# A change to a kernel

A Trainium2 kernel in Tile. Each change is traced through the code before it is run; then its result is given, and at the end why.

## The inputs

From the reference program:

~~~python
D_MODEL = 1024
BATCH = 1
SEQ = 2048
DEPTH = 1
D_MIX = D_MODEL
GLA_HEADS = 4
GLA_DV = (D_MIX // 2) // GLA_HEADS
GLA_DK = GLA_DV // 2
GLA_LOWRANK = 16
GLA_TAU = 16.0
GLA_CHUNK = 16
ATT_HEADS = 8
ATT_HD = (D_MIX - GLA_HEADS * GLA_DV) // ATT_HEADS
DILATIONS = ((128, 1), (512, 4), (2048, 16))
ATT_BLOCK = 128
N_GROUPS = 4
EXPERTS_PER_GROUP = 8
N_EXPERTS = N_GROUPS * EXPERTS_PER_GROUP
TOP_K = 2
D_FF_EXPERT = 512
MOE_BLOCK = 128
EPS = 1e-6
GLA_QK = GLA_HEADS * GLA_DK
GLA_V = GLA_HEADS * GLA_DV
ATT_W = ATT_HEADS * ATT_HD
IN_SIZES = (GLA_QK, GLA_QK, GLA_V, GLA_V, GLA_LOWRANK, ATT_W, ATT_W, ATT_W)
IN_SPLITS = tuple(sum(IN_SIZES[:i + 1]) for i in range(len(IN_SIZES) - 1))
IN_COLS = sum(IN_SIZES)
kernel_name = 'hymba_gla_dilated_hmoe'
_drawn_inputs = setup_inputs
def setup_inputs(seed: int = 0) -> dict:
    key = jax.random.key(seed)
    ks = jax.random.split(key, 17)
    nrm = jax.random.normal
    f = jnp.float32
    return {
        'x': nrm(ks[0], (BATCH, SEQ, D_MODEL), f),
        'norm1_g': 1.0 + 0.02 * nrm(ks[1], (DEPTH, D_MODEL), f),
        'w_in': nrm(ks[2], (DEPTH, D_MODEL, IN_COLS), f) * D_MODEL ** -0.5,
        'gla_gate_w2': nrm(ks[3], (DEPTH, GLA_LOWRANK, GLA_QK), f) * GLA_LOWRANK ** -0.5,
        'gla_gate_b': 0.1 * nrm(ks[4], (DEPTH, GLA_QK), f),
        'gla_norm_g': 1.0 + 0.02 * nrm(ks[5], (DEPTH, GLA_DV), f),
        'w_out': nrm(ks[6], (DEPTH, D_MIX, D_MODEL), f) * D_MIX ** -0.5,
        'norm2_g': 1.0 + 0.02 * nrm(ks[7], (DEPTH, D_MODEL), f),
        'router_group_w': nrm(ks[8], (DEPTH, D_MODEL, N_GROUPS), f) * D_MODEL ** -0.5,
        'router_group_b': 0.01 * nrm(ks[9], (DEPTH, N_GROUPS), f),
        'router_expert_w': nrm(ks[10], (DEPTH, D_MODEL, N_EXPERTS), f) * D_MODEL ** -0.5,
        'router_expert_b': 0.01 * nrm(ks[11], (DEPTH, N_EXPERTS), f),
        'expert_w1': nrm(ks[12], (DEPTH, N_EXPERTS, D_MODEL, D_FF_EXPERT), f) * D_MODEL ** -0.5,
        'expert_w3': nrm(ks[13], (DEPTH, N_EXPERTS, D_MODEL, D_FF_EXPERT), f) * D_MODEL ** -0.5,
        'expert_w2': nrm(ks[14], (DEPTH, N_EXPERTS, D_FF_EXPERT, D_MODEL), f) * D_FF_EXPERT ** -0.5,
        'final_norm_g': 1.0 + 0.02 * nrm(ks[15], (D_MODEL,), f),
    }
def setup_inputs(seed=0):
    import zlib
    import numpy as np
    out = dict(_drawn_inputs(seed))
    spreads = {}
    factors = {'gla_norm_g': 2.705,
     'router_group_b': 15.344,
     'router_expert_b': 3.781,
     'final_norm_g': 8.177,
     'norm2_g': 2.737}
    for name, (base, spread) in spreads.items():
        noise = np.random.default_rng([zlib.crc32(name.encode()), seed]).standard_normal(out[name].shape)
        drawn = base * np.exp(spread * noise) if base else spread * noise
        out[name] = jnp.asarray(drawn.astype(out[name].dtype))
    for name, factor in factors.items():
        out[name] = (out[name] * factor).astype(out[name].dtype)
    return out
~~~

## The kernel

This version passes the check below. Parts that the changes do not touch are left out, as marked.

~~~python
from contextlib import ExitStack
from functools import partial
from itertools import chain
import concourse.bass as bass
import concourse.tile as tile
from concourse import mybir
F32 = mybir.dt.float32
F32R = mybir.dt.float32r
BF = mybir.dt.bfloat16
I32 = mybir.dt.int32
AF = mybir.ActivationFunctionType
OP = mybir.AluOpType
AX = mybir.AxisListType
PSUM = bass.MemoryType.PSUM
T = 2048
D = 1024
KD = D // 128
NT = T // 128
EPS = 1e-6
SLOTS = 160
# ... lines 21 to 27 stand in the diff
    for w in main:
        if w is None:
            units -= 1
            if units == 0:
                return
            continue
        owed += w * share
        while owed > 0:
            got = next(fill, 0)
            if got == 0:
                return
            owed -= got or 0
def drain(*steps):
    for _ in chain(*steps):
        pass
class Layer:
    def __init__(self, tc, a, scratch):
        self.tc, self.nc, self.a = tc, tc.nc, a
        s = scratch
        self.gqT = s("gqT", (256, T))
        self.gkT = s("gkT", (256, T))
        self.aqs, self.akh, self.akl = (s(n, (1024, T)) for n in ("aqs", "akh", "akl"))
        self.gv = s("gv", (T, 512))
        self.gs = s("gs", (T, 512))
        self.av = s("av", (4, T, 128))
        self.la_d = s("la_d", (T, 256))
        self.hp = s("hp", (T, D))
        self.og = s("og", (T, 512))
        self.stat = s("stat", (4, 192, 128))
        self.fac = s("fac", (4, 3, 2 * T))
        self.oT = s("oT", (512, T))
# ... lines 59 to 65 stand in the diff
    def pool(self, st, name, bufs, **k):
        return st.enter_context(self.tc.tile_pool(name=name, bufs=bufs, reuse_waits="tile", **k))
    def consts(self, pool):
        nc = self.nc
        self.ident = pool.tile([128, 128], F32, name="ident")
        nc.sync.dma_start(self.ident, self.a["c_ident"])
        self.mhalf = pool.tile([128, 1], F32, name="mhalf")
# ... lines 73 to 80 stand in the diff
        self.cpool = pool
    def late_consts(self):
        nc, pool = self.nc, self.cpool
        for k, shape in (("tri16", (128, 128)), ("gmask", (128, 5, 64)), ("kcol", (128, 2))):
            t = pool.tile(list(shape), F32, name=k)
            nc.sync.dma_start(t if len(shape) == 2 else t.rearrange("p a b -> p (a b)"), self.a["c_" + k])
            setattr(self, k, t)
        self.kcol, self.gcol = self.kcol[:, 0:1], self.kcol[:, 1:2]
    def blanks(self):
        nc = self.nc
        zero = self.cpool.tile([128, 64], F32, name="zero")
        nc.gpsimd.memset(zero, 0.0)
        sts = [nc.gpsimd.dma_start(self.table.rearrange("(p r) c -> p (r c)", p=128), self.a["c_table"].rearrange("(p r) c -> p (r c)", p=128))]
        for t in (self.n2, self.acc):
            sts.append(nc.gpsimd.dma_start(t[T:T + 128, :].rearrange("p (a c) -> p a c", c=64), zero.unsqueeze(1).broadcast_to((128, D // 64, 64))))
        sts.append(nc.gpsimd.dma_start(self.acc[T + 128].rearrange("(p c) -> p c", c=64), zero[0:D // 64]))
        for st in sts:
            self.behind(st, self.powed, "the first tiles come first")
    def behind(self, later, earlier, reason):
        self.tc.add_manual_dep(later.ins, earlier.ins.name, mybir.DependencyInfo(mybir.DependencyClass.NoSync, mybir.DependencyReason.SCHED_ONLY), reason=reason)
    def rstd(self, out, ss, scale, eps):
        nc = self.nc
        nc.vector.tensor_scalar(out, ss, scale, eps, OP.mult, OP.add)
        self.powed = nc.gpsimd.tensor_tensor(out, out, self.mhalf.broadcast_to(out.shape) if out.shape[1] != 1 else self.mhalf, OP.pow)
    def front(self):
        tc, nc, a = self.tc, self.nc, self.a
        with ExitStack() as st:
            pool = partial(self.pool, st)
            keep = pool("a_keep", 1)
            np_ = pool("a_n", 2)
            xp = pool("a_x", 3)
            wp = pool("a_w", 2)
            sp = pool("a_st", 3)
            mps = pool("a_mps", 3, space=PSUM)
            ps1 = self.ps1 = self.pool(self.glast, "g_ps1", 3, space=PSUM, side="right")
            g1 = keep.tile([128, D], F32, name="g1")
            nc.scalar.dma_start(g1, a["norm1_g"].broadcast_to((128, D)))
            nh, nl = {}, {}
            def norm_tile(i):
# ... lines 120 to 123 left out
                x = xp.tile([128, D], F32, name="x")
# ... lines 125 to 127 left out
                self.rstd(ss, ss, 1.0 / D, EPS)
                nc.vector.scalar_tensor_tensor(x, x, ss, g1, op0=OP.mult, op1=OP.mult)
                for u in range(2):
# ... lines 131 to 135 left out
                    nc.vector.tensor_tensor(l, tp, h.bitcast(F32), OP.subtract)
                    yield 0.45
            def split_w(c0, n, hi, lo):
                src = a["w_in"][0].rearrange("(k p) c -> p k c", p=128)
                for u in range(2):
# ... lines 141 to 144 left out
                    nc.vector.tensor_tensor(lo[:, ks], raw, hi[:, ks].bitcast(F32), OP.subtract)
# ... lines 146 to 150 left out
            def dmajor(w, q, dst, row0):
                hi, lo = w
                for m in range(2):
# ... lines 154 to 162 left out
                    if dst in ("aq", "ak"):
# ... lines 164 to 169 left out
                        nc.vector.tensor_tensor(v(ol), p, v(oh).bitcast(F32), OP.subtract)
# ... lines 171 to 211 left out
            def lowrank(q):
# ... lines 213 to 224 left out
                for t2 in range(2):
# ... lines 226 to 235 left out
                    nc.vector.scalar_tensor_tensor(u, u, 0.0, e, op0=OP.min, op1=OP.subtract)
# ... lines 237 to 255 left out
            def att_cols(h, after):
# ... lines 257 to 266 left out
                for n, q in enumerate(qs):
                    yield from dmajor(wq, q, "aq", 256)
                    yield from dmajor(wk, q, "ak", 256)
                    if after:
# ... lines 271 to 281 left out
            first = gla_cols(0)
            weave(first, chain(*(norm_tile(i) for i in range(4, 8))), 0.4)
            self.blanks()
            drain(first)
# ... lines 286 to 293 left out
    def gla(self, st):
# ... lines 295 to 302 left out
        ac = keep.tile([128, 2, 4, 64], F32, name="acc")
# ... lines 304 to 315 left out
            V = io.tile([128, 2, 512], F32, name="V")
# ... lines 317 to 320 left out
        def unit(n, lt, ql, kl, V, gs):
            nc.vector.tensor_scalar(lt, lt, -640.0, None, OP.max)
            gp = ps1.tile([128, 4, 128], F32, name="t")
            for p in range(2):
                for c in range(2):
                    nc.tensor.matmul(gp[:, 2 * p + c, :], lt[:, c, p * 128:(p + 1) * 128], self.tri16, start=True, stop=True, skip_group_check=True)
            G = ew.tile([128, 512], F32, name="G", bufs=1)
            nc.scalar.copy(G, gp.rearrange("p c t -> p (c t)"))
            Gc = G.rearrange("p (c t) -> p c t", t=128)
            yield 1.5
            d = ew.tile([128, 512], F32, name="d")
            nc.vector.tensor_tensor(d.rearrange("p (c t) -> p c t", t=128), Gc[:, :, 127:128].broadcast_to((128, 4, 128)), Gc, OP.subtract)
            nc.scalar.activation(d, d, AF.Exp)
            e = ew.tile([128, 512], F32, name="f")
            nc.scalar.activation(e, G, AF.Exp)
# ... lines 336 to 343 left out
            def products(s, kx, qx):
                if s % 2 == 0:
                    box.append(lps.tile([128, 2, 2, 4, 64], F32, name="lev"))
# ... lines 347 to 358 left out
                if s < 5:
                    m = self.gmask[:, s, :].bitcast(I32).unsqueeze(1).unsqueeze(1).broadcast_to((128, 2, 4, 64))
# ... lines 361 to 363 left out
            Gb = G.rearrange("p (m l) -> p m l", l=4)
            b = ew.tile([128, 512], F32, name="d")
            nc.vector.tensor_tensor(b.rearrange("p (m l) -> p m l", l=4), Gb, Gb[:, :, 1:2].broadcast_to((128, 128, 4)), OP.subtract)
# ... lines 367 to 372 left out
            last = (kh, b)
# ... lines 374 to 379 left out
            for s, l in enumerate((4, 8, 16, 32, 64)):
                f = ew.tile([128, 512], F32, name="f")
                two = lambda t: t.rearrange("p (m two l) -> p m two l", two=2, l=l)
                fv, gv, qv, kv = two(f), two(G), two(ql), two(kl)
                ref = gv[:, :, 0, l - 1:l].broadcast_to((128, 256 // l, l))
                nc.vector.tensor_tensor(fv[:, :, 0, :], ref, gv[:, :, 0, :], OP.subtract)
                nc.vector.tensor_tensor(fv[:, :, 1, :], gv[:, :, 1, :], ref, OP.subtract)
                nc.scalar.activation(f, f, AF.Exp)
                X = ew.tile([128, 512], F32, name="X", bufs=3)
                Xv = two(X)
                products(s, *last)
                nc.vector.tensor_tensor(Xv[:, :, 0, :], kv[:, :, 0, :], fv[:, :, 0, :], OP.mult)
                nc.vector.tensor_tensor(Xv[:, :, 1, :], qv[:, :, 1, :], fv[:, :, 1, :], OP.mult)
                last = (X, X)
                yield 3.0
            products(5, *last)
# ... lines 396 to 398 left out
            for c in range(2):
# ... lines 400 to 409 left out
                if i < NT - 1:
# ... lines 411 to 437 left out
        for n in range(8):
            cur = nxt
            u = unit(n, *cur)
            for s, w in enumerate(u):
# ... lines 442 to 447 left out
    def att(self, gla, left):
# ... lines 449 to 454 left out
        KH, KL, QS = (keep.tile([128, 2, T], F32, name=x) for x in ("kh", "kl", "qs"))
        out = self.out_gla(opools, fps)
        next(out)
        V, OU, stat = {}, {}, {}
# ... lines 459 to 484 left out
        def qcols(br, blk):
# ... lines 486 to 490 left out
            return slice(blk, T, 16)
        def score(p, br, blk):
            if (br, blk) == (0, 0):
                stat[p] = pools["on"].tile([128, 3, 2, 2, 16], F32, name="st", bufs=2)
# ... lines 495 to 517 left out
        def weigh(p, br, blk, kbs, PT):
            g, b4 = divmod(blk, 4)
            if blk == 0:
                OU[p, br] = pools["on"].tile([128, T], F32, name=f"o{br}", bufs=2)
            if b4 == 0:
                po[0] = pools["ops"].tile([128, 4, 128], F32, name="po")
            for x, kb in enumerate(kbs):
                for h in range(2):
                    hs = slice(64 * h, 64 * h + 64)
                    self.last = nc.tensor.matmul(po[0][hs, b4, :], (V[p, br, 0][:, kb, hs] if br else V[p, kb // 8][:, kb % 8, hs]), PT[:, h, x, :], start=b4 == 0 and x == 0,
# ... lines 528 to 554 left out
        def shares(p):
# ... lines 556 to 563 left out
            for b in range(3):
                nc.vector.tensor_tensor(as_(f[lo, b], b), as_(mn[lo], b), tok(nd[lo], b), OP.subtract)
# ... lines 566 to 575 left out
        def combine(p, n, eng):
            c = slice(n * 512, (n + 1) * 512)
            fb = pools["sm"].tile([128, 3, 512], F32, name="fb", bufs=2)
            for h in range(2):
                nc.sync.dma_start(fb[64 * h:64 * h + 64], self.fac[p][:, h * T + n * 512:h * T + n * 512 + 512].unsqueeze(0).broadcast_to((64, 3, 512)))
# ... lines 581 to 585 left out
        def steps():
            units = [(p, br, blk) for p in range(4) for br, half in ((0, 0), (2, 0), (1, 0), (0, 1))
                     for blk in (range(16) if br else range(8 * half, 8 * half + 8))]
            late = {}
# ... lines 590 to 593 left out
            for i in range(N + 3):
                u = units[i] if i < N else None
                if u:
                    p, br, blk = u
                    one.append(score(*u))
                    if p < 3:
                        for v in {(1, 3): [(2,)], (0, 11): [(0, 0)], (0, 12): [(1,)]}.get((br, blk), ()):
                            load_v(p + 1, *v)
                        for c in {(1, 15): ((0, 512), (512, 896)), (0, 11): ((896, 1408),), (0, 15): ((1408, T),)}.get((br, blk), ()):
# ... lines 603 to 605 left out
                    if (br, blk) == (0, 15) and p < 3:
                        sh = shares(p)
                        late[i + 2] = lambda p=p: sums(p)
                        for t in (16, 17, 19):
                            late[i + t] = lambda sh=sh: next(sh, None)
                        for n in range(4):
                            late[i + 24 + 2 * n] = lambda p=p, n=n: combine(p, n, nc.gpsimd)
                if one and (len(one) > 2 or not u):
                    two.append(turn(*one.pop(0)))
                if two and (len(two) > 1 or not u):
                    weigh(*two.pop(0))
                if i in late:
                    late.pop(i)()
# ... lines 619 to 631 left out
        def tail():
            parts = iter(range(0, T, 512))
            for n, w in enumerate(gla):
# ... lines 635 to 646 left out
        for n, bufs in (("on", 1), ("sm", 1)):
            pools[n] = self.pool(right, "t_" + n, bufs, side="right")
        for n, bufs in (("masks", 1), ("v", 1), ("wk", 3)):
# ... lines 650 to 657 left out
    def out_gla(self, pools, fps):
# ... lines 659 to 662 left out
        def placed(k, ins):
            if k == 0 and self.last:
                self.behind(ins, self.last, "kept for where attention leaves the tensor engine idle")
# ... lines 666 to 669 left out
        def turn(og):
# ... lines 671 to 676 left out
            nc.vector.tensor_tensor(ol, t, oh.bitcast(F32), OP.subtract)
            return oh, ol
        cur, og = turn(load(0)), load(1)
        yield 0.45
        for i in range(NT):
            rows = slice(i * 128, (i + 1) * 128)
            oh, ol = cur
            xs = []
            for f in range(2):
                xs.append(io.tile([128, 512], F32, name="xr", bufs=4))
                nc.sync.dma_start(xs[f], a["x"][0, rows, f * 512:(f + 1) * 512])
            for f in range(2):
# ... lines 689 to 699 left out
                if f == 0 and i + 1 < NT:
                    cur, og = turn(og), load(i + 2) if i + 2 < NT else None
                    yield 0.45
            yield None
    def split_wout(self, keep, half, raws):
        nc = self.nc
        hi = keep.tile([128, 4, D], F32R, name="woh")
        lo = keep.tile([128, 4, D], F32R, name="wol")
        for n in range(8):
# ... lines 709 to 712 left out
            nc.vector.tensor_tensor(lo[:, k, c], raw, hi[:, k, c].bitcast(F32), OP.subtract)
        return hi, lo
    def mid(self, st):
# ... lines 716 to 725 left out
        g2 = keep.tile([128, D], F32, name="g2")
        nc.sync.dma_start(g2, a["norm2_g"].broadcast_to((128, D)))
# ... lines 728 to 734 left out
        rc = keep.tile([128, SLOTS + 32 + 16 + 32], F32, name="rc")
# ... lines 736 to 743 left out
        nc.vector.tensor_copy(tokm, rc[:, SLOTS + 48:].rearrange("p (t c) -> p t c", c=2))
        islot = keep.tile([128, SLOTS], BF, name="islot")
        nc.vector.tensor_copy(islot, rc[:, 0:SLOTS])
        nc.vector.tensor_copy(self.tok, rc[:, SLOTS + 32:SLOTS + 48])
        consts = rc[:, 0:32], islot, rc[:, SLOTS:SLOTS + 32], rc[:, SLOTS + 32:SLOTS + 48], tokm, tri, one
        def load(i):
# ... lines 750 to 752 left out
            h = io.tile([128, D], F32, name="h")
            self.loads.append(nc.sync.dma_start(h, self.hp[rows, :]))
            return ot, h
        def split(ot, h):
# ... lines 757 to 759 left out
            nc.vector.tensor_tensor(ol, ot, oh.bitcast(F32), OP.subtract)
            return oh, ol, h
        def project(i, between, oh, ol, h):
            rows = slice(i * 128, (i + 1) * 128)
            ss = wk.tile([128, 2], F32, name="ss")
            n2 = wk.tile([128, D], F32, name="n2")
            for f in range(2):
# ... lines 767 to 774 left out
                if f == 0:
                    between()
                    nc.vector.tensor_scalar(ss[:, 0:1], ss[:, 0:1], 1.0 / D, EPS, OP.mult, OP.add)
            nc.sync.dma_start(self.acc[rows, :], h)
            nc.vector.scalar_tensor_tensor(ss[:, 1:2], ss[:, 1:2], 1.0 / D, ss[:, 0:1], op0=OP.mult, op1=OP.add)
# ... lines 780 to 794 left out
        def logits(i, n):
            j, u0 = divmod(i, 2)
            b, at = divmod(i, 4)
            if at == 0:
                lg[b] = rt.tile([128, 4, NR], F32, name="lg")
# ... lines 800 to 819 left out
        raw = load(0)
        cur, raw = split(*raw), load(1)
        n2 = None
        def rank(i):
            nonlocal cum, ids
            for _ in range(4):
                if scatters and i < NT:
                    scatters.pop(0)()
            j, late = divmod(i - 3, 2)
            if i == NT:
                logits(i - 2, 1)
            if i >= 3 and late == 0 and j < NT // 2:
                logits(*((2 * j, 2) if i < NT else (2 * j + 1, 1)))
                if j % 2:
                    cum, ids, more = self.route(rt, sps, lg[j // 2], 2 * j - 2, 4, cum, ids, *consts)
                    scatters.extend(more)
        for i in range(NT + 2):
            yield
            if i == 2:
                rt = self.pool(st, "m_rt", 2, side="right")
            if i < NT:
                nxt, raw = (split(*raw) if i + 1 < NT else None), (load(i + 2) if i + 2 < NT else None)
                prev, n2 = n2, project(i, partial(rank, i), *cur)
                cur = nxt
# ... lines 844 to 848 left out
        self.behind(nc.scalar.activation(self.warm, self.mhalf, AF.Silu), self.exped, "the experts' function comes in before they start")
        G = [self.e_in.tile([128, D], F32, name="G", bufs=2) for _ in range(2)]
        R = self.e_in.tile([64, D], F32, name="R")
        self.first = {e: (G[e], R[32 * e:32 * e + 32], 32 * e) for e in range(2)}
        idx = rt.tile([128, 3], I32, name="idx", bufs=1)
        for p, c in ((128, slice(0, 2)), (64, slice(2, 3))):
            v = ids[0:p, 2 * c.start:2 * c.stop].rearrange("p (u c) -> p u c", c=2)
            nc.vector.scalar_tensor_tensor(idx[0:p, c], v[:, :, 0], float(T), v[:, :, 1], op0=OP.add, op1=OP.add)
        for t, x in ((R, idx[0:64, 2:3]), (G[0], idx[:, 0:1]), (G[1], idx[:, 1:2])):
            g = nc.gpsimd.indirect_dma_start(out=t, out_offset=None, in_=self.n2, in_offset=bass.IndirectOffsetOnAxis(ap=x, axis=0))
        for f in scatters:
            self.behind(f(), g, "the first experts' tokens come before the table")
        self.overflow(rt, sps, cum, one)
    def route(self, rt, sps, lg, t0, B, cum, ids, iota, islot, ebase, tokid, tokm, tri, one):
        nc = self.nc
        BIG = 1.0e30
        V = nc.vector
        tl = lambda n, *s, dt=F32: rt.tile([128, *s], dt, name=f"{n}{B}", bufs=1)
# ... lines 867 to 869 left out
        def first_max(x, n, name):
# ... lines 871 to 873 left out
            V.tensor_tensor(oh, x, bc(m, n), OP.is_equal)
# ... lines 875 to 877 left out
            V.tensor_tensor(oh, oh, bc(f, n), OP.is_equal)
# ... lines 879 to 882 left out
        V.tensor_tensor(ge, g, bc(gm, 4), OP.subtract)
        nc.scalar.activation(ge, ge, AF.Exp)
        gp = tl("gp", B)
        V.tensor_reduce(gp, ge, AX.X, OP.add)
        V.reciprocal(gp, gp)
# ... lines 888 to 897 left out
        V.tensor_tensor(d, v2, v1, OP.subtract)
# ... lines 899 to 902 left out
        V.tensor_tensor(gate[:, :, 0], p1, gp, OP.mult)
# ... lines 904 to 906 left out
        cums = rt.tile([128, B, 32], BF, name="cum", bufs=2)
# ... lines 908 to 921 left out
        for b in range(B):
            for e in range(2):
                oh = rt.tile([128, SLOTS], BF, name="oh", bufs=4)
                V.tensor_scalar(oh, islot, x[:, b, e:e + 1], None, OP.is_equal)
                for o, c, t in ((128, 0, pr[:, 128 + 2 * e:130 + 2 * e]), (32, 128, pr[32 * e:32 * e + 32, 132:134])):
                    nc.tensor.matmul(t, oh[:, c:c + o], tokm[:, t0 + b], start=False, stop=b == B - 1, skip_group_check=True)
        now = rt.tile([128, 6], F32, name="ids", bufs=2)
# ... lines 929 to 935 left out
        V.tensor_tensor(R, pb, ebase.unsqueeze(1).broadcast_to((128, B, 32)), OP.add)
        sl = tl("sl", 2, B)
        si = rt.tile([128, 2, B], I32, name=f"si{B}", bufs=2)
        for k, M in enumerate((M1, M2)):
            V.tensor_tensor(M, M, R, OP.mult)
            V.tensor_reduce(sl[:, k], M, AX.X, OP.add)
        V.tensor_copy(si, sl)
        ent = rt.tile([128, B, 2, 2], I32, name=f"ent{B}", bufs=2)
        for b in range(B):
            V.tensor_copy(ent[:, b, :, 0], tokid[:, t0 + b:t0 + b + 1].broadcast_to((128, 2)))
        V.tensor_copy(ent[:, :, :, 1].bitcast(F32), gate)
        V.tensor_copy(self.late[:, t0:t0 + B], goh[:, :, 3])
        def scatter(b, k):
            st = nc.gpsimd.indirect_dma_start(out=self.table, out_offset=bass.IndirectOffsetOnAxis(ap=si[:, k, b:b + 1], axis=0),
                                              in_=ent[:, b, k, :], in_offset=None)
            for other in self.entries:
                self.tc.declare_no_dep(st.ins, other.ins, reason="every entry has a row of its own")
            self.entries.append(st)
            return st
        return cum, now, [partial(scatter, b, k) for b in range(B) for k in range(2)]
    def overflow(self, rt, sps, cum, one):
        nc = self.nc
        V = nc.vector
        pc = sps.tile([128, 32], F32, name="sm")
        nc.tensor.matmul(pc, one, cum, start=True, stop=True)
        x = rt.tile([128, 32], F32, name="ox")
        V.tensor_scalar(x, pc, float(127 - SLOTS), 0.0, OP.add, OP.max)
        xi = rt.tile([128, 32], I32, name="oxi")
        V.tensor_copy(xi, x)
        V.tensor_scalar(xi, xi, 7, None, OP.arith_shift_right)
        V.tensor_copy(x, xi)
        end = rt.tile([128, 32], F32, name="oe")
        z = rt.tile([128, 32], F32, name="oz")
        V.memset(z, 0.0)
# ... lines 970 to 987 stand in the diff
        late, tok = self.late, wk.tile([128, NT], F32, name="pk", bufs=1)
        V.tensor_copy(tok, self.tok)
        tri, one = (wk.tile([128, 128], F32, name="p" + n, bufs=1) for n in "to")
        nc.sync.dma_start(tri, self.a["c_stri"])
        V.memset(one, 1.0)
        ps = sps.tile([128, 2, NT], F32, name="r")
        nc.tensor.matmul(ps[:, 0], tri, late, start=True, stop=False, skip_group_check=True)
        nc.tensor.matmul(ps[:, 1], one, late, start=False, stop=True, skip_group_check=True)
        before, end, pos, x = (wk.tile([128, NT], F32, name="p" + n, bufs=1) for n in "bepx")
        V.memset(x, 0.0)
        V.tensor_tensor_scan(end, ps[:, 1], x, 0.0, OP.add, OP.add)
        V.tensor_tensor(before, end, ps[:, 1], OP.subtract)
        V.tensor_tensor(before, before, ps[:, 0], OP.add)
        V.tensor_scalar(x, tok, -1.0, float(T - 1), OP.mult, OP.add)
        V.tensor_tensor(x, x, late, OP.mult)
        V.tensor_tensor(x, x, tok, OP.add)
        V.tensor_tensor(pos, x, before, OP.subtract)
        V.tensor_copy(self.pos, pos)
        V.tensor_scalar(self.pos, self.pos, 7, None, OP.arith_shift_right)
        V.tensor_copy(x, self.pos)
        V.tensor_scalar(pos, pos, 16.0, None, OP.mult)
# ... lines 1009 to 1019 stand in the diff
        self.rp = self.pool(self.moest, "e_raw", 6, side="right")
        self.firstst = ExitStack()
        self.e_in = self.pool(self.firstst, "e_in", 1, side="right")
    def moe(self):
        tc, nc, a = self.tc, self.nc, self.a
        with self.moest as st:
            pool = partial(self.pool, st)
            rp = self.rp
            keep = pool("e_keep", 1)
            fg = keep.tile([128, D], F32, name="fg")
            wp = pool("e_w", 5)
            gp = pool("e_g", 2)
            mm = pool("e_mm", 4, space=PSUM)
            tps = pool("e_tps", 1, space=PSUM)
            rps = pool("e_rps", 2, space=PSUM)
            acc4 = self.acc.rearrange("t (g c) -> (t g) c", g=4)
            table = self.table.rearrange("(e r) c -> r e c", e=NE)
            itA = keep.tile([128, NE, 2], I32, name="it")
            irA = keep.tile([128, NE, 2], I32, name="ir")
            i4A = keep.tile([128, NE], I32, name="i4")
            def entries(es):
                ld = [nc.sync.dma_start(itA[:, es], table[0:128, es])]
                for g in range(4):
                    ld.append(nc.sync.dma_start(irA[32 * g:32 * g + 32, es], table[128:160, es]))
                for l in ld:
                    for st in self.entries:
                        tc.add_manual_dep(l.ins, st.ins.name, mybir.DependencyInfo(mybir.DependencyClass.Sync, mybir.DependencyReason.DATA),
                                          reason="the whole table is read")
                f4 = gp.tile([128, NE], F32, name="f4", bufs=1)
                nc.vector.tensor_copy(f4[:, es], irA[:, es, 0])
                nc.vector.tensor_scalar(f4[:, es], f4[:, es], 4.0, self.gcol, OP.mult, OP.add)
                nc.vector.tensor_copy(i4A[:, es], f4[:, es])
            places = keep.tile([128, NT], I32, name="places")
            soon = keep.tile([128, NT], I32, name="soon")
            def order():
                nc.sync.dma_start(fg, a["final_norm_g"].unsqueeze(0).broadcast_to((128, D)))
                free = self.order(gp, rps)
                sts = []
                for b in range(NT):
                    st = nc.gpsimd.indirect_dma_start(out=self.perm, out_offset=bass.IndirectOffsetOnAxis(ap=self.pos[:, b:b + 1], axis=0),
                                                      in_=self.tok[:, b:b + 1], in_offset=None)
                    for other in sts:
                        tc.declare_no_dep(st.ins, other.ins, reason="every token has a row of its own")
                    sts.append(st)
                l = nc.sync.dma_start(places, self.perm.rearrange("(p j) c -> p (j c)", p=128))
                for st in sts:
                    tc.add_manual_dep(l.ins, st.ins.name, mybir.DependencyInfo(mybir.DependencyClass.Sync, mybir.DependencyReason.DATA),
                                      reason="the whole table is read")
                x = gp.tile([128, NT], F32, name="pf", bufs=1)
                nc.vector.tensor_scalar(x, places, float(-T - 128), None, OP.add)
                nc.vector.tensor_tensor(x, x, free, OP.mult)
                nc.vector.tensor_scalar(soon, x, float(T + 128), None, OP.add)
            adds, takes, gives = [], [], []
            def take(j, x):
                at = (soon if j < NB else places)[:, j:j + 1]
                t = nc.gpsimd.indirect_dma_start(out=x, out_offset=None, in_=self.acc, in_offset=bass.IndirectOffsetOnAxis(ap=at, axis=0))
                if j < NB:
                    for other in adds:
# ... lines 1078 to 1091 stand in the diff
                    g = nc.gpsimd.indirect_dma_start(out=a["out"][0], out_offset=bass.IndirectOffsetOnAxis(ap=at, axis=0), in_=x, in_offset=None)
                    if isinstance(j, int):
                        for other in gives:
                            tc.declare_no_dep(g.ins, other.ins, reason="every token is in one block")
                        gives.append(g)
            def pairs(js):
                out = []
                for n in range(0, len(js), 2):
                    raw = rp.tile([128, 2, D], F32, name="raw")
                    out.append([take(j, raw[:, u]) for u, j in enumerate(js[n:n + 2])])
                return out
            def added(st, e):
                if e is not None and e >= 24:
                    for other in takes:
                        tc.declare_no_dep(st.ins, other.ins, reason="no tokens of the last group")
                    adds.append(st)
            def weights(e, after={}):
                parts = []
                for name, kk, n in (("expert_w1", 8, 512), ("expert_w3", 8, 512), ("expert_w2", 4, 1024)):
                    w = a[name][0, e] if isinstance(e, int) else a[name][0, bass.ds(e, 1)].rearrange("o k n -> (o k) n")
                    w = w.rearrange("(k p) n -> p k n", p=128)
                    for half in range(2):
                        ks = slice(half * kk // 2, (half + 1) * kk // 2)
                        parts.append((w[:, ks, :], kk // 2, n))
                out = []
                for part, (src, kk, n) in enumerate(parts[i] for i in (0, 2, 1, 3, 4, 5)):
                    raw = rp.tile([128, kk, n], F32, name="raw")
                    ld = nc.sync.dma_start(raw, src)
                    if isinstance(e, int) and e == 0:
                        self.behind(ld, self.loads[3 + 2 * part], "the loads of the tiles before the experts come first")
                    hi = wp.tile([128, kk, n], F32R, name="hi")
                    lo = wp.tile([128, kk, n], F32R, name="lo")
                    split = nc.scalar.copy(hi, raw), nc.vector.tensor_tensor(lo, raw, hi.bitcast(F32), OP.subtract)
                    if part in after:
                        for later, earlier in after[part]:
                            self.behind(split[later], earlier, "what the tensor engine waits for comes first")
                    out.append((raw, hi, lo))
                w1a, w3a, w1b, w3b, w2a, w2b = out
                return (w1a, w1b), (w3a, w3b), (w2a, w2b)
            def gather(e):
                G = gp.tile([128, D], F32, name="G", bufs=3)
                nc.gpsimd.indirect_dma_start(out=G, out_offset=None, in_=self.n2,
                                             in_offset=bass.IndirectOffsetOnAxis(ap=itA[:, e, 0:1], axis=0))
                R = gp.tile([32, D], F32, name="R")
                nc.gpsimd.indirect_dma_start(out=R, out_offset=None, in_=self.n2,
                                             in_offset=bass.IndirectOffsetOnAxis(ap=irA[0:32, e, 0:1], axis=0))
                return G, R
            def turn(G, R, at=0):
                tp = tps.tile([128, KD, 128], F32, name="tp")
                for k in range(KD):
                    nc.tensor.transpose(tp[:, k, :], G[:, k * 128:(k + 1) * 128], self.ident)
                nh = gp.tile([128, KD, 128], F32R, name="nh")
                nl = gp.tile([128, KD, 128], F32R, name="nl")
                self.turned = nc.scalar.copy(nh, tp), nc.vector.tensor_tensor(nl, tp, nh.bitcast(F32), OP.subtract)
# ... lines 1146 to 1150 left out
                nr = gp.tile([128, KD, 32], F32, name="nr")
                nc.vector.tensor_copy(nr, tr)
                return nh, nl, nr
            def up(w, x):
                nh, nl, nr = x
                ps = []
                for m in range(2):
                    p = mm.tile([128, 512], F32, name="mm")
                    ps.append(p)
# ... lines 1160 to 1175 left out
                h = gp.tile([128, 512], F32, name="h")
# ... lines 1177 to 1179 left out
                if nr is not None:
                    hr = gp.tile([128, 256], F32, name="hr")
# ... lines 1182 to 1184 left out
            def across(h, hr):
# ... lines 1186 to 1188 left out
                hh = gp.tile([128, 4, 128], F32R, name="hh")
                hl = gp.tile([128, 4, 128], F32R, name="hl")
                self.crossed = nc.scalar.copy(hh, tp), nc.vector.tensor_tensor(hl, tp, hh.bitcast(F32), OP.subtract)
                ht = None
                if hr is not None:
# ... lines 1194 to 1196 left out
                    ht = gp.tile([128, 2, 2, 32], F32, name="ht")
                    nc.vector.tensor_copy(ht, tr.rearrange("p c (u s) -> p u c s", u=2))
                return hh, hl, ht
            def down(w2, x, it, irs, e=None):
                hh, hl, ht = x
                y = yp.tile([128, D], F32, name="y", bufs=2)
                gate = it[:, 1:2].bitcast(F32)
# ... lines 1204 to 1215 left out
                added(nc.gpsimd.indirect_dma_start(out=self.acc, out_offset=bass.IndirectOffsetOnAxis(ap=it[:, 0:1], axis=0),
                                                   in_=y, in_offset=None, compute_op=OP.add), e)
                if ht is not None:
                    ir, i4 = irs
                    pr = rps.tile([128, 256], F32, name="r")
                    for k in range(4):
                        raw = w2[k // 2][0]
                        for g in range(4):
                            nc.tensor.matmul(pr[32 * g:32 * g + 32], ht[:, k // 2, k % 2, :], raw[:, k % 2, g * 256:g * 256 + 256],
                                             start=k == 0, stop=k == 3, skip_group_check=True, tile_position=(0, 32 * g))
                    yr = yp.tile([128, 256], F32, name="yr", bufs=2)
                    nc.vector.tensor_scalar(yr, pr, ir[:, 1:2].bitcast(F32), None, OP.mult)
                    added(nc.gpsimd.indirect_dma_start(out=acc4, out_offset=bass.IndirectOffsetOnAxis(ap=i4, axis=0),
                                                       in_=yr, in_offset=None, compute_op=OP.add), e)
            G = self.first
            x = turn(*G.pop(0))
            entries(slice(0, NE))
            held = {0: lambda: {p: list(enumerate(self.turned))[p < 4:] for p in range(2, 6)},
                    1: lambda: {p: list(enumerate(self.crossed))[p < 2:] for p in range(1, 6)}}
            for e in range(NE):
                w1, w3, w2 = weights(e, held.get(e, lambda: {})())
                if e + 2 < NE:
                    G[e + 2] = gather(e + 2)
                h = across(*up((w1, w3), x))
                if e + 1 < NE:
                    x = turn(*G.pop(e + 1))
                    for t, c in zip(self.turned, self.crossed):
                        self.behind(t, c, "what the tensor engine waits for comes first")
                if e == 0:
                    self.firstst.close()
                    yp = pool("e_y", 1)
                down(w2, h, itA[:, e], (irA[:, e], i4A[:, e:e + 1]), e)
                if e == 1:
# ... lines 1249 to 1260 stand in the diff
                nc.scalar.dma_start(it, self.table[bass.ds(r, 128)])
                gx = gp.tile([128, D], F32, name="G", bufs=3)
                nc.gpsimd.indirect_dma_start(out=gx, out_offset=None, in_=self.n2,
                                             in_offset=bass.IndirectOffsetOnAxis(ap=it[:, 0:1], axis=0))
# ... lines 1265 to 1279 stand in the diff
    i = np.arange(128)
    c["ident"] = np.eye(128)
    c["tri16"] = (i[:, None] <= i[None, :]) / 16.0
    j, q = i[:, None] % 64, np.arange(64)[None, :]
    gm = [(j // 4 == q // 4) & (j <= q)]
    for l in (4, 8, 16, 32):
        gm.append((q // l == j // l + 1) & (j // l % 2 == 0))
    c["gmask"] = np.stack(gm, 1)
    am = []
    for pos in (4 * (i % 32) + i // 32, i, i):
        qp, kp = i[:, None], pos[None, :]
        am.append(np.where(np.concatenate([kp >= qp, kp <= qp], 1), 0.0, -1.0e30))
    c["amask"] = np.stack(am, 1)
    tok = np.arange(16) * 128 + i[:, None]
    row = lambda v: v + 0 * i[:, None]
    c["rconst"] = np.concatenate([row(np.arange(SLOTS)), row(np.arange(32) * STRIDE), tok,
                                  np.stack([tok - T - i[:, None], row(i[:, None] + np.zeros(16))], 2).reshape(128, 32)], 1)
    c["kcol"] = np.stack([i, i // 32], 1)
    c["stri"] = i[:, None] < i[None, :]
    tab = np.zeros((NE * STRIDE, 2), np.int32)
    tab[:, 0] = T + np.arange(NE * STRIDE) % STRIDE % 128
    return {"table": tab} | {k: np.ascontiguousarray(v.reshape(128, -1), dtype=np.float32) for k, v in c.items()}
def build(tc, a, scratch, start=None, stop=None):
    L = Layer(tc, a, scratch)
    with tc.tile_pool(name="consts", bufs=1) as cp:
        L.consts(cp)
        L.glast = ExitStack()
        gla = iter(())
        if start in (None, "front"):
            gla = L.front()
        if stop == "front":
            drain(gla)
            L.glast.close()
            return
        left = ExitStack()
        if start in (None, "front", "att"):
            right, last = L.att(gla, left)
        else:
            right, last = ExitStack(), lambda n: None
# ... lines 1319 to 1321 left out
        if stop == "att":
            for n in range(1, 4):
                last(n)
# ... lines 1325 to 1327 left out
        for i, _ in enumerate(L.mids):
            if i < 3:
                last(i + 1)
# ... lines 1331 to 1339 left out
def kernel(**inputs):
# ... lines 1341 to 1347 left out
    a["out"] = nc.dram_tensor("out", (1, T, D), F32, kind="ExternalOutput").ap()
# ... lines 1349 to 1354 left out
~~~

## The check

Each version is built for the chip and then run in the instruction-level simulator with its race detector on. The run must end, and the outputs must be finite and agree with the reference within bounds. A version can fail by a data race, a semaphore race, a deadlock, NaN or inf, wrong values, a read of memory that it has not written, or a refusal by the build. The simulator fills memory that was never written with NaN and refuses most reads of bytes that still belong to an earlier tile. Tile gives a tile its slot at its first write; tiles of one tag take their slots in the order in which the code first writes them, while other ready work may be reordered; a deadlock over slots is found when the kernel is built.

## Change 1, to the kernel above

~~~diff
--- before.py
+++ after.py
@@ -21,7 +21,7 @@
 SHARES = (2.2, 1.4, 0.8)
 NE = 32
 STRIDE = SLOTS + 128 * ((T - SLOTS + 127) // 128)
-NB = 11
+NB = (T - 8 * SLOTS // 2) // 128
 COL = dict(gq=0, gk=256, gv=512, gr=1024, glr=1536, aq=1552, ak=2064, av=2576)
 def weave(main, fill, share, units=0):
     owed = 0.0
@@ -59,7 +59,7 @@
         self.n2 = s("n2", (T + 128, D))
         self.acc = s("acc", (T + 129, D))
         self.table = s("table", (NE * STRIDE, 2), I32)
-        self.ovl = s("ovl", (128, 2), I32)
+        self.ovl = s("ovl", (128, 3), I32)
         self.perm = s("perm", (T, 1), I32)
         self.entries, self.loads = [], []
         self.last = None
@@ -73,8 +73,7 @@
         nc.gpsimd.memset(self.mhalf, -0.5)
         self.warm = pool.tile([128, 1], F32, name="warm")
         nc.scalar.activation(self.warm, self.mhalf, AF.Square)
-        self.ovn = pool.tile([1, 2], I32, name="ovn")
-        self.over = pool.tile([1, 1], F32, name="over")
+        self.ovn = pool.tile([1, 1], I32, name="ovn")
         self.late = pool.tile([128, NT], F32, name="late")
         self.pos = pool.tile([128, NT], I32, name="pos")
         self.tok = pool.tile([128, NT], I32, name="tok")
@@ -970,18 +969,19 @@
         V.tensor_tensor_scan(end, x, z, 0.0, OP.add, OP.add)
         k = self.kcol
         V.tensor_scalar(z, end, k, None, OP.is_le)
-        e = rt.tile([128, 2], F32, name="oeb")
+        e = rt.tile([128, 3], F32, name="oeb")
         V.tensor_reduce(e[:, 0:1], z, AX.X, OP.add)
         V.tensor_tensor(z, z, x, OP.mult)
         V.tensor_reduce(e[:, 1:2], z, AX.X, OP.add)
         V.tensor_tensor(e[:, 1:2], k, e[:, 1:2], OP.subtract)
         V.tensor_scalar(e[:, 1:2], e[:, 1:2], 128.0, float(SLOTS), OP.mult, OP.add)
         V.scalar_tensor_tensor(e[:, 1:2], e[:, 0:1], float(STRIDE), e[:, 1:2], op0=OP.mult, op1=OP.add)
-        ei = rt.tile([128, 2], I32, name="oei")
+        V.tensor_scalar(e[:, 2:3], k, end[:, 31:32], -1.0, OP.subtract, OP.is_equal)
+        V.tensor_scalar(e[:, 2:3], e[:, 2:3], float(NT), None, OP.mult)
+        ei = rt.tile([128, 3], I32, name="oei")
         V.tensor_copy(ei, e)
         nc.sync.dma_start(self.ovl, ei)
-        V.tensor_copy(self.ovn[:, 0:1], end[0:1, 31:32])
-        V.tensor_copy(self.over, end[0:1, 31:32])
+        V.tensor_copy(self.ovn, end[0:1, 31:32])
     def order(self, wk, sps):
         nc = self.nc
         V = nc.vector
@@ -1009,11 +1009,6 @@
         V.scalar_tensor_tensor(pos, x, float(1 - T), pos, op0=OP.mult, op1=OP.add)
         V.tensor_copy(self.pos, pos)
         V.tensor_scalar(tok, tok, end[:, NT - 1:NT], float(T), OP.add, OP.is_lt)
-        again = self.over
-        V.tensor_scalar(end[0:1, 0:1], end[0:1, NT - 1:NT], float(T - 128 * NB), None, OP.is_gt)
-        V.tensor_tensor(again, again, end[0:1, 0:1], OP.add)
-        V.tensor_scalar(again, again, 0.0, float(NB), OP.is_gt, OP.mult)
-        V.tensor_copy(self.ovn[:, 1:2], again)
         return tok
     def moe_raw(self):
         self.moest = ExitStack()
@@ -1078,14 +1073,12 @@
                         tc.declare_no_dep(t.ins, other.ins, reason="no tokens of the last group")
                     takes.append(t)
                 return j, x
-            def finish(some, after=None):
+            def finish(some):
                 ss = gp.tile([128, 4], F32, name="ss")
                 for n, (_, x) in enumerate(some):
                     junk = gp.tile([128, D], BF, name="junk", bufs=1)
                     nc.scalar.activation(junk, x, AF.Square, accum_out=ss[:, n:n + 1])
                 self.rstd(ss[:, 0:len(some)], ss[:, 0:len(some)], 1.0 / D, EPS)
-                if after:
-                    self.behind(self.powed, after, "the last experts' tokens come first")
                 for n, (j, x) in enumerate(some):
                     nc.vector.scalar_tensor_tensor(x, x, ss[:, n:n + 1], fg, op0=OP.mult, op1=OP.mult)
                     at = places[:, j:j + 1] if isinstance(j, int) else j
@@ -1249,12 +1242,14 @@
                     order()
             some = [[take(j, gp.tile([128, D], F32, name="G", bufs=3)) for j in range(3)]] + pairs(range(3, NB))
             finish(some.pop(0))
-            n = nc.values_load(self.ovn[:, 0:1], min_val=0, max_val=64)
-            ov = gp.tile([1, 256], I32, name="ov", bufs=1)
+            for x in some + pairs(range(NB, NT)):
+                finish(x)
+            n = nc.values_load(self.ovn, min_val=0, max_val=64)
+            ov = gp.tile([1, 384], I32, name="ov", bufs=1)
             nc.sync.dma_start(ov, self.ovl.rearrange("k c -> (k c)").unsqueeze(0))
             with tc.For_i(0, n, 1) as i:
-                cur = gp.tile([1, 2], I32, name="cur", bufs=1)
-                nc.vector.tensor_copy(cur, ov[:, bass.ds(i * 2, 2)])
+                cur = gp.tile([1, 3], I32, name="cur", bufs=1)
+                nc.vector.tensor_copy(cur, ov[:, bass.ds(i * 3, 3)])
                 e = nc.values_load(cur[:, 0:1], engines=[mybir.EngineType.SP], min_val=0, max_val=31)
                 r = nc.values_load(cur[:, 1:2], engines=[mybir.EngineType.Activation], min_val=0, max_val=NE * STRIDE - 128)
                 it = gp.tile([128, 2], I32, name="itx", bufs=1)
@@ -1265,15 +1260,13 @@
                 w1, w3, w2 = weights(e)
                 x = turn(gx, None)
                 down(w2, across(*up((w1, w3), x)), it, None)
-            for x in some + pairs(range(NB, NT)):
-                finish(x)
-            n = nc.values_load(self.ovn[:, 1:2], min_val=0, max_val=NB)
-            with tc.For_i(0, n, 1) as i:
-                it = gp.tile([128, 1], I32, name="ita", bufs=1)
-                nc.vector.tensor_copy(it, places[:, bass.ds(i, 1)])
-                x = gp.tile([128, D], F32, name="G", bufs=3)
-                nc.gpsimd.indirect_dma_start(out=x, out_offset=None, in_=self.acc, in_offset=bass.IndirectOffsetOnAxis(ap=it, axis=0))
-                finish([(it, x)])
+                m = nc.values_load(cur[:, 2:3], min_val=0, max_val=NT)
+                with tc.For_i(0, m, 1) as j:
+                    it = gp.tile([128, 1], I32, name="ita", bufs=1)
+                    nc.vector.tensor_copy(it, places[:, bass.ds(j, 1)])
+                    x = gp.tile([128, D], F32, name="G", bufs=3)
+                    nc.gpsimd.indirect_dma_start(out=x, out_offset=None, in_=self.acc, in_offset=bass.IndirectOffsetOnAxis(ap=it, axis=0))
+                    finish([(it, x)])
 def constants():
     import numpy as np
     c = {}
~~~

### Trace

1. The diff, hunk by hunk.
- `NB` becomes `(T - 8 * SLOTS // 2) // 128`.
- DRAM scratch `ovl` goes from (128, 2) to (128, 3).
- `ovn` shrinks to [1, 1] and `over` is removed.
- In `overflow`, `oeb` and `oei` become [128, 3]. Two VectorE instructions fill column 2, and `ovn` gets `end[0:1, 31:32]`.
- In `order`, the `again` block that wrote `ovn[:, 1:2]` is removed.
- `finish` loses `after` and its `behind` edge.
- `for x in some + pairs(range(NB, NT)): finish(x)` moves in front of the overflow loop. This touches tags `raw` (pool `e_raw`, 6 slots), `ss` and `junk`, and DRAM `acc` and `out`.
- `ov` becomes [1, 384] and `cur` [1, 3], indexed by `i * 3`.
- The redo loop moves inside the overflow loop, with bound `m` from `cur[:, 2:3]` and `max_val=NT`.

2. `NB`: 8 × 160 = 1280, 1280 // 2 = 640, 2048 − 640 = 1408, 1408 // 128 = 11. The value is unchanged.

3. Column 2 of `e`.
- `k` is `kcol[:, 0:1]`, a [128, 1] fp32 tile holding the partition number. `end[:, 31:32]` is a [128, 1] fp32 pointer scalar in SBUF.
- `pc` comes from `matmul(pc, one, cum)`. The fill of this `one` is left out, but the existing line `tensor_scalar(z, end, k, None, OP.is_le)` already needs `end` valid on all 128 partitions.
- Both operands start at partition 0. The form of pointer then immediate already appears in `tensor_scalar(tok, tok, end[:, NT - 1:NT], float(T), OP.add, OP.is_lt)`, and the pointer is a one-column SBUF operand read per partition.
- (k − n == −1) holds only at row n − 1, which then holds 16. For n = 0 no row matches.
- All three columns are written before `tensor_copy(ei, e)`, so the DMA to `ovl` carries written bytes only.

4. Shapes and indices.
- `ovl` flattened is 384 words, equal to `ov`.
- Trip i reads words 3i..3i+2: 0..2 on trip 0, 93..95 on trip 31, and 189..191 on trip 63, all below 384.
- `cur[:, 0:1]` and `cur[:, 1:2]` remain the expert and the table row.
- With n = 3, m is 0, 0, 16. In the inner loop j runs 0..15 over the 16 columns of `places`.
- `ovn` is written whole in `overflow` before `values_load`. No printed line still reads `over` or `ovn[:, 1:2]`.
- Growth is 512 bytes for `ov` and a few bytes elsewhere, so no space sum is needed.

5. Slots of `raw`.
- `pairs(range(3, 11))` makes four tiles: (3,4), (5,6), (7,8), (9,10). `pairs(range(11, 16))` makes three: (11,12), (13,14), and (15) half filled.
- `some + pairs(...)` is evaluated before the first `finish`, so seven tiles are written in the code against 6 slots. The passing code also had these seven before its finishes.
- Does the seventh gather block what frees a slot? The first slot is freed after `finish` of (3,4), whose `rstd` power and scatter run on GpSimd, the engine that issues the seventh gather.
- The tag order binds only first writes of `raw`. The power and the scatter are other ready work and may be placed ahead of the waiting gather.
- The finish of (3,4) uses, beside its own `raw` tile, `ss` (2 slots), `junk` (1 slot), `mhalf`, `fg` and `places`, and none depends on the seventh tile. No cycle forms.
- Inside the loop, `weights(e)` formerly had 2 free `raw` slots, because four were held across the loop. It now has all six.

6. Slots of `G`. The overflow body takes `gx` with tag `G` (3 slots), and `turn(gx, None)` finishes reading it. The inner loop takes one more as `x`. At most two are live, so the tag does not run out. `ss`, `junk` and `ita` are allocated and consumed within one inner trip.

7. Order on `acc` for the moved takes.
- Blocks j < 11 keep their `declare_no_dep` against `adds` and use `soon`, as before.
- Blocks 11..15 take the path `at = places`, and only `if j < NB:` declares no dependency. Their gathers therefore wait on the accumulating scatters of expert 31.
- Loop scatters call `down(..., it, None)` with `e=None`, so `added` drops no edge. They write `acc` after reads that Tile tracks.
- The inner gather reads `acc` after the same trip's scatter, also with no dropped edge.

8. Order on `out`.
- Static finishes drop edges among `gives`, since each token sits in one block.
- In the inner loop `j` is the tile `it`, so `isinstance(j, int)` is false and no edge of this scatter to earlier writes of `out` is declared away.
- Successive inner trips are separated by the loop's back-edge drain and barrier.

9. The removed `after` edge. The printed calls are `finish(some.pop(0))`, `finish(x)` and `finish([(it, x)])`, and none passes `after`. The edge was scheduling-only (`NoSync`), so no wait disappears with it.

10. Values with overflow, n > 0. The 16 blocks are finished early with incomplete sums. The last trip adds its expert and then redoes all 16 blocks from `places`, overwriting every row of `out`. The result is complete.

11. Values without overflow, n = 0. The old `again` also forced a redo when the late count L exceeded 640. Is that case lost?
- Late tokens belong to the last group of 8 experts, two entries each.
- Without overflow those experts hold at most 8 × 160 = 1280 entries, so L ≤ 640, which is the formula for `NB`. The dropped condition implies overflow.
- Positions: a non-late token sits at tok − before, and a late one at 2047 − before.
- The stored row is 16·(pos mod 128) + (pos >> 7), so block j holds positions 128j..128j+127.
- `free` is tok + L < 2048, evaluated at the position given by `tok`. With L ≤ 640 every position below 1408 is free, and blocks 0..10 hold no late token.
- With L > 640 the early blocks read the zero row T + 128 and write finite values, which the redo of step 10 replaces.

12. Nested dynamic loop.
- `values_load(cur[:, 2:3], ...)` on all engines reads `cur` after this trip's `tensor_copy`. The next trip's write comes behind the back-edge barrier.
- The nesting adds live registers for m, j and the `places` offset beside n, i, e and r.
- The Trainium skill does not say how many registers an engine has, so the total cannot be formed. The printed lines show only a handful of values, and no refusal follows from them.
- A zero-trip inner loop has the same form as the old redo loop with bound 0.

13. Weighing. No step reached a failure. The open risks are a build refusal over the nested loop, and a slot deadlock from seven `raw` tiles, which step 5 closes by reordering. The riskiest new access is the inner gather of `acc` followed by the rewrite of `out`. It is closed by `e=None` in `added` and by `if isinstance(j, int):`, which leave the dependencies in place. The forecast is a pass.

Verdict before the run: it passes the check (chance of passing: 70 in 100).

### Result

The version passed the check.

## Why change 1 passed

A near version deadlocked:

~~~text
DeadlockException: Deadlock detected!
Tile raw_20992 (needed by I-20952, BassTileLoopBlock from kernel.py::1257) is waiting for a slot of tag 'raw' (without tag= or offset=, a tile's tag is its name) of pool 'e_raw' (bufs=6); only 2 of that tag's slots are held (by raw_20901, raw_20908), but this control-flow block can't start until as many are free as its body uses.
If the tiles on a line above must be live at the same time, raise bufs= for their tag or give some of them another tag.
  line 1354, in kernel: with tile.TileContext(nc, schedule_with_timeline_sim=True) as tc:
~~~

From that version to this one (the hunks that bear on the fault; 6 others are left out):

~~~diff
--- before.py
+++ after.py
@@ -22,6 +22,5 @@
 NE = 32
 STRIDE = SLOTS + 128 * ((T - SLOTS + 127) // 128)
-NB = 11
-LATE, LT = 2, -1
+NB = (T - 8 * SLOTS // 2) // 128
 COL = dict(gq=0, gk=256, gv=512, gr=1024, glr=1536, aq=1552, ak=2064, av=2576)
 def weave(main, fill, share, units=0):
@@ -1079,7 +1073,6 @@
                         tc.declare_no_dep(t.ins, other.ins, reason="no tokens of the last group")
                     takes.append(t)
-                ends.append(t)
                 return j, x
-            def finish(some, after=None):
+            def finish(some):
                 ss = gp.tile([128, 4], F32, name="ss")
                 for n, (_, x) in enumerate(some):
@@ -1087,6 +1080,4 @@
                     nc.scalar.activation(junk, x, AF.Square, accum_out=ss[:, n:n + 1])
                 self.rstd(ss[:, 0:len(some)], ss[:, 0:len(some)], 1.0 / D, EPS)
-                if after:
-                    self.behind(self.powed, after, "the last loads come first")
                 for n, (j, x) in enumerate(some):
                     nc.vector.scalar_tensor_tensor(x, x, ss[:, n:n + 1], fg, op0=OP.mult, op1=OP.mult)
@@ -1252,10 +1243,12 @@
             some = [[take(j, gp.tile([128, D], F32, name="G", bufs=3)) for j in range(3)]] + pairs(range(3, NB))
             finish(some.pop(0))
-            n = nc.values_load(self.ovn[:, 0:1], min_val=0, max_val=64)
-            ov = gp.tile([1, 256], I32, name="ov", bufs=1)
+            for x in some + pairs(range(NB, NT)):
+                finish(x)
+            n = nc.values_load(self.ovn, min_val=0, max_val=64)
+            ov = gp.tile([1, 384], I32, name="ov", bufs=1)
             nc.sync.dma_start(ov, self.ovl.rearrange("k c -> (k c)").unsqueeze(0))
             with tc.For_i(0, n, 1) as i:
-                cur = gp.tile([1, 2], I32, name="cur", bufs=1)
-                nc.vector.tensor_copy(cur, ov[:, bass.ds(i * 2, 2)])
+                cur = gp.tile([1, 3], I32, name="cur", bufs=1)
+                nc.vector.tensor_copy(cur, ov[:, bass.ds(i * 3, 3)])
                 e = nc.values_load(cur[:, 0:1], engines=[mybir.EngineType.SP], min_val=0, max_val=31)
                 r = nc.values_load(cur[:, 1:2], engines=[mybir.EngineType.Activation], min_val=0, max_val=NE * STRIDE - 128)
@@ -1268,14 +1261,11 @@
                 x = turn(gx, None)
                 down(w2, across(*up((w1, w3), x)), it, None)
-            late = pairs(range(NB, NT))
-            for n, x in enumerate(some + late):
-                finish(x, ends[LT] if LATE <= n < len(some) else None)
-            n = nc.values_load(self.ovn[:, 1:2], min_val=0, max_val=NB)
-            with tc.For_i(0, n, 1) as i:
-                it = gp.tile([128, 1], I32, name="ita", bufs=1)
-                nc.vector.tensor_copy(it, places[:, bass.ds(i, 1)])
-                x = gp.tile([128, D], F32, name="G", bufs=3)
-                nc.gpsimd.indirect_dma_start(out=x, out_offset=None, in_=self.acc, in_offset=bass.IndirectOffsetOnAxis(ap=it, axis=0))
-                finish([(it, x)])
+                m = nc.values_load(cur[:, 2:3], min_val=0, max_val=NT)
+                with tc.For_i(0, m, 1) as j:
+                    it = gp.tile([128, 1], I32, name="ita", bufs=1)
+                    nc.vector.tensor_copy(it, places[:, bass.ds(j, 1)])
+                    x = gp.tile([128, D], F32, name="G", bufs=3)
+                    nc.gpsimd.indirect_dma_start(out=x, out_offset=None, in_=self.acc, in_offset=bass.IndirectOffsetOnAxis(ap=it, axis=0))
+                    finish([(it, x)])
 def constants():
     import numpy as np
~~~

The fragile place is tag `raw` (pool `e_raw`, 6 slots) at the overflow loop, whose `weights(e)` takes six `raw` tiles. The deciding rule comes from the message: a control-flow block cannot start until as many slots are free as its body uses.

In the near version `some` holds four `raw` tiles. With `LATE, LT = 2, -1`, `finish(x, ends[LT] if LATE <= n < len(some) else None)` puts the power of n = 2 and 3 behind the gather of block 15. That gather is traced after the loop and reads `acc`, which the loop writes. The loop waits for slots, the two tiles wait for the gather, and the gather waits for the loop. The two held tiles, raw_20901 and raw_20908, are likely blocks (7,8) and (9,10). Four free slots were too few. The build found the cycle, so no program exists.

Here `for x in some + pairs(range(NB, NT)): finish(x)` stands before the loop and `after` is gone. All seven tiles are released without waiting on the loop.

The kernel before the change also finished these tiles after the loop, but no call passed `after`, so the finishes of the four tiles in `some` were likely scheduled ahead of it. The simulator pass settles nothing about the chip.

The trace in hindsight. Step 5 decided it (all six `raw` slots reach the loop), with step 9 (no call passes `after`). Step 13 ranked another access as riskiest.

Step 5 is false in "formerly had 2 free `raw` slots, because four were held across the loop". By the message the loop does not start even with 4 free, so four tiles cannot have been held across it.

The pass settles two doubts: the nested loop builds, and seven `raw` tiles fit through six slots. Whether n exceeded 0 on these inputs is not shown, so the redo of step 10 may be not run.

Step 3 rested on the left-out fill of `one`. Step 11 rested on the left-out `goh` for the meaning of `late`.

To carry over. When tiles of a tag are written before a Tile dynamic loop whose body uses the same tag, and they leave fewer slots free than the body uses, check that their last readers depend on nothing in the loop and on nothing after it that waits for the loop, scheduling-only edges included. The loop cannot start until as many slots are free as its body uses.
